# Hybrid attention encoder layer with gated branches and top-two mixture of experts

A Trainium2 kernel in Tile, and a series of changes to it. Each change is traced through the code, then its result is given.

The kernel normalises 512 tokens, runs attention branches with gated outputs, applies the output projection, and ends in a shared feed-forward block and 16 routed experts. TensorE does most products as three matmuls over a float32r high part and a low part, which `split` makes on ScalarE and VectorE. Most weights pass through rotating slots: `wstart` loads a raw `w0` tile on `nc.sync`, and `wsplit` turns it into a `w1` (high) and a `w2` (low) tile taken from the pools listed in `wps`. `region` traces the second half of the projection and the work from there to the experts token by token from `ORDER`, inside `tc.manual_schedule()`, so that part keeps the written order on each engine. Tile supplies all semaphores, and a slot is given again only after every reader of its earlier tile.

## The inputs

The reference program's inputs, by name, type and shape:

~~~text
x: float32 [1, 512, 1024]
positions: int32 [1, 512]
ln_in_g: float32 [1024]
ln_in_b: float32 [1024]
w_in: float32 [1, 1024, 8352]
b_gate: float32 [1, 3072]
lam_q1: float32 [1, 64]
lam_k1: float32 [1, 64]
lam_q2: float32 [1, 64]
lam_k2: float32 [1, 64]
diff_norm_g: float32 [1, 128]
mla_q_norm_g: float32 [1, 384]
mla_kv_norm_g: float32 [1, 256]
w_mla_qb: float32 [1, 384, 768]
w_mla_kvb: float32 [1, 256, 1024]
w_branch_a: float32 [1, 512, 1024]
w_branch_b: float32 [1, 512, 1024]
w_branch_c: float32 [1, 512, 1024]
w_out: float32 [1, 1024, 1024]
ln1_g: float32 [1, 1024]
ln1_b: float32 [1, 1024]
router_w: float32 [1024, 16]
router_bias: float32 [16]
w_exp_gate: float32 [1, 16, 1024, 256]
w_exp_up: float32 [1, 16, 1024, 256]
w_exp_down: float32 [1, 16, 256, 1024]
w_sh_gate: float32 [1, 1024, 256]
w_sh_up: float32 [1, 1024, 256]
w_sh_down: float32 [1, 256, 1024]
ln2_g: float32 [1, 1024]
ln2_b: float32 [1, 1024]
~~~

## The kernel

This version passes the check below. Parts that the changes do not touch are left out, as marked.

~~~python
import math
from contextlib import ExitStack
import concourse.bass as bass
import concourse.tile as tile
from concourse import mybir
from concourse._compat import with_exitstack
import concourse._compat as _compat
def _warn_once_fixed(msg, *args, **kwargs):
    pass
_compat.warn_once_per_call_stack = _warn_once_fixed
_compat.log.warn_once_per_call_stack = _warn_once_fixed
try:
    import concourse.bass as _b
    _b.log.warn_once_per_call_stack = _warn_once_fixed
except Exception:
    pass
F32 = mybir.dt.float32
FR = mybir.dt.float32r
BF = mybir.dt.bfloat16
I32 = mybir.dt.int32
AF = mybir.ActivationFunctionType
OP = mybir.AluOpType
AX = mybir.AxisListType
PSUM = bass.MemoryType.PSUM
DRAM = bass.MemoryType.DRAM
D = 1024
S = 512
NT = 4
KB = 8
NE = 16
NL = 2
CAP = 128
ALPHA = 2.0 ** 0.25
LAM_INIT = 0.8 - 0.6 * math.exp(-0.0)
WCH = 2048
NEG = -1e30
THETA = 500000.0
PLAN = "P0 P1 S0 A0 P2 S2 A1 P3 P4 S3 A2 P5 S5 A3 L0 L1 L2 N T Q0 H0 H1 Q1 H2 H3 Q2 H4 H5 Q3 H6 H7 P6 P7 S6 P8 S7 P9 C0 P10 S9 P11 S10 P12 C1 P13 S12 P14 S13 P15 C2 P16 S15 P17 S16 C3"
ORDER = ("P20 P30 P21 P31 a0 P22 g0 P32 a1 T0 g1 P23 R0 a2 T1 P33 b g2 w a3 R1 g3 T2 s0 G0 R2 q T3 R3 r f0 G1 h0 G2 k o0 "
         "i0 o1 i1 o2 i2 f1 h1 G3 f2 D0 h2 l f3 D1 h3 s1 D2 D3")
class Body:
    def __init__(self, ctx, tc, a, stop=None, dbg=None, cap=CAP):
        self.ctx, self.tc, self.nc, self.a = ctx, tc, tc.nc, a
        self.stop, self.dbg, self.cap = stop, dbg or {}, cap
        self.alt = 0
    def dump(self, name, ap):
        if name in self.dbg:
            self.nc.sync.dma_start(self.dbg[name], ap)
    def recip_sqrt(self, pool, v, eps, n):
        steps = self.recip_sqrt_steps(pool, v, eps, n)
        while True:
            try:
                next(steps)
            except StopIteration as r:
                return r.value
    def recip_sqrt_steps(self, pool, v, eps, n):
        nc = self.nc
        ve = pool.tile([128, n], F32, name="rs_v", bufs=4)
        y = pool.tile([128, n], F32, name="rs_y", bufs=4)
        t = pool.tile([128, n], F32, name="rs_t", bufs=4)
# ... lines 61 to 72 left out
    def mm3(self, out, lh, ll, rh, rl, start, stop):
        nc = self.nc
        nc.tensor.matmul(out, lh, rh, start=start, stop=False)
        nc.tensor.matmul(out, lh, rl, start=False, stop=False)
        nc.tensor.matmul(out, ll, rh, start=False, stop=stop)
    def slot_tile(self, kind):
        n = self.wn[kind]
        self.wn[kind] = (n + 1) % sum(b[kind] for _, *b in self.wps)
        for pool, *b in self.wps:
            if n < b[kind]:
                return pool.tile([128, self.wlen], FR if kind else F32, name=f"w{kind}", bufs=b[kind])
            n -= b[kind]
    def wpools(self, wlen, *pools):
        self.wlen, self.wps, self.wn = wlen, list(pools), [0, 0, 0]
    def wstart(self, src, n):
        raw = self.slot_tile(0)
        self.nc.sync.dma_start(raw[:, :n], src)
        return raw
    def wsplit(self, raw, n, steps=1):
        hi, lo = self.slot_tile(1), self.slot_tile(2)
        for i in range(0, n, n // steps):
            cs = slice(i, i + n // steps)
            self.split(hi[:, cs], lo[:, cs], raw[:, cs])
        return hi, lo
    def wload(self, src, n):
        return self.wsplit(self.wstart(src, n), n)
    def split(self, hi, lo, src):
        nc = self.nc
        nc.scalar.activation(hi, src, AF.Copy)
        nc.vector.tensor_sub(lo, src, hi.bitcast(F32))
    def evac(self, out, src):
        self.alt ^= 1
        if self.alt:
            self.nc.scalar.activation(out, src, AF.Copy)
        else:
            self.nc.vector.tensor_copy(out, src)
    def mm_bank(self):
        return self.ps.tile([128, 512], F32, name="mm", bufs=2)
    def tr_bank(self):
        return self.ps.tile([128, 512], F32, name="tr", bufs=2)
    def sc_bank(self):
        return self.ps.tile([128, 512], F32, name="sc", bufs=2)
    def pv_bank(self):
        return self.ps.tile([128, 512], F32, name="pv", bufs=1)
    def consts(self):
        nc, tc, ctx = self.nc, self.tc, self.ctx
        cp = self.cp = ctx.enter_context(tc.tile_pool(name="consts", bufs=1))
        self.wctx = ExitStack()
        self.wp = self.wctx.enter_context(tc.tile_pool(name="w", bufs=2))
        self.wpools(1024, (self.wp, 2, 3, 3))
        self.ps = ctx.enter_context(tc.tile_pool(name="psum", bufs=1, space=PSUM))
        self.dp = ctx.enter_context(tc.tile_pool(name="dram", bufs=1, space=DRAM))
        self.pos = cp.tile([128, NT], I32, name="pos")
        nc.gpsimd.dma_start(self.pos, self.a["positions"])
        self.inv = cp.tile([128, 24], F32, name="inv")
        nc.gpsimd.dma_start(self.inv, self.a["inv_freq"].to_broadcast([128, 24]))
        self.jp = cp.tile([128, 128], I32, name="jp")
        nc.gpsimd.iota(self.jp, pattern=[[1, 128]], base=0, channel_multiplier=-1)
        self.idf = cp.tile([128, 128], F32, name="idf")
        nc.vector.tensor_scalar(self.idf, self.jp, 0.0, None, op0=OP.is_equal)
        self.idr = cp.tile([128, 128], FR, name="idr")
        nc.vector.tensor_scalar(self.idr, self.jp, 0.0, None, op0=OP.is_equal)
    def rope_tables(self):
        nc, cp = self.nc, self.cp
        W = 24
        posf = cp.tile([128, NT], F32, name="posf")
# ... lines 139 to 141 left out
        for n in ("ang", "k", "kh", "kl", "t", "u", "cos", "sin"):
            f[n] = (cp if n in ("cos", "sin") else self.t0).tile([128, NT, W], F32, name="rp_" + n)
# ... lines 144 to 146 left out
        def rnd(out, src, scale):
            v.tensor_scalar(out, src, scale, None, op0=OP.mult)
            v.tensor_scalar(out, out, 12582912.0, None, op0=OP.add)
            v.tensor_scalar(out, out, -12582912.0, None, op0=OP.add)
# ... lines 151 to 156 left out
        for bits in (9, 21, 33):
            c = math.floor(rest * 2.0 ** bits) / 2.0 ** bits
            parts.append(c)
            rest -= c
        parts.append(rest)
        for c in parts:
            v.tensor_scalar(f["t"], f["kh"], 1024.0 * c, None, op0=OP.mult)
# ... lines 164 to 166 left out
        PI = 3.1415925
# ... lines 168 to 174 left out
    def masks(self):
        nc, cp = self.nc, self.cp
        dm = self.jp
        mk = cp.tile([128, 9, 128], BF, name="mk")
        ta = self.t0.tile([128, 128], F32, name="mk_a")
        tb = self.t0.tile([128, 128], F32, name="mk_b")
# ... lines 181 to 193 left out
        ki = self.t0.tile([128, 128], I32, name="mk_i")
# ... lines 195 to 197 left out
    def vectors(self):
        nc, cp, a = self.nc, self.cp, self.a
        def cols(name, n):
            t = cp.tile([128, n], F32, name="v_" + name)
            nc.gpsimd.dma_start(t, a[name])
            return t
# ... lines 204 to 209 left out
        lam = self.t0.tile([128, 4, 64], F32, name="lam")
        nc.gpsimd.dma_start(lam, a["lam"].to_broadcast([128, 256]))
        pr = self.t0.tile([128, 2, 64], F32, name="lam_p")
        nc.vector.tensor_mul(pr, lam[:, 0:4:2, :], lam[:, 1:4:2, :])
        sm = cp.tile([128, 2], F32, name="lam_s")
        nc.vector.reduce_sum(sm, pr, axis=AX.X)
        nc.scalar.activation(sm, sm, AF.Exp)
        self.nlam = cp.tile([128, 1], F32, name="nlam")
        nc.vector.tensor_sub(self.nlam, sm[:, 1:2], sm[:, 0:1])
        nc.vector.tensor_scalar(self.nlam, self.nlam, -LAM_INIT, None, op0=OP.add)
        self.ones = cp.tile([128, 128], F32, name="ones")
        nc.vector.memset(self.ones, 1.0 / 128)
        self.eps6 = cp.tile([128, 1], F32, name="eps6")
        nc.vector.memset(self.eps6, 1e-6)
    def ln_norm(self, pool, x, gb):
        nc = self.nc
        st = pool.tile([128, 2, 6], F32, name="ln_st", bufs=2)
        for i in range(2):
            nc.vector.bn_stats(st[:, i, :], x[:, i * 512:(i + 1) * 512])
        mv = pool.tile([128, 2], F32, name="ln_mv", bufs=2)
        nc.vector.bn_aggr(mv, st)
        rs = self.recip_sqrt(pool, mv[:, 1:2], 1e-5, 1)
        nm = pool.tile([128, 1], F32, name="ln_nm", bufs=2)
        nc.vector.scalar_tensor_tensor(nm, mv[:, 0:1], -1.0, rs, op0=OP.mult, op1=OP.mult)
# ... lines 234 to 246 left out
    def ln_in(self):
        nc, tc, a = self.nc, self.tc, self.a
        self.xctx = ExitStack()
        xp = self.xctx.enter_context(tc.tile_pool(name="xnT", bufs=1, side="right", reuse_waits="tile"))
        self.xh = xp.tile([128, KB, S], FR, name="xh")
        self.xl = xp.tile([128, KB, S], FR, name="xl")
        self.octx = ExitStack()
        self.op = self.octx.enter_context(tc.tile_pool(name="outs", bufs=1, side="right", reuse_waits="tile"))
        self.xn_dram = self.dp.tile([NT, 128, D], F32, name="xn_dram")
        with tc.tile_pool(name="ln0", bufs=1) as lp:
            xs = []
            xin = a["x"].rearrange("(i c) d -> c i d", c=NT)
            for c in range(NT):
                xt = lp.tile([128, D], F32, name="x_in", bufs=NT)
                nc.sync.dma_start(xt, xin[c])
                xs.append(xt)
            gb = lp.tile([128, 2, D], F32, name="gb")
# ... lines 264 to 269 left out
    def proj(self, src, ncols, use):
        n = 4 * ncols
        W = [[t[:, :n].rearrange("p (k n) -> p k n", k=4) for t in self.wload(src[:, i * n:(i + 1) * n], n)]
# ... lines 273 to 282 left out
    def rope(self, q, nh, off, half, coff):
# ... lines 284 to 289 left out
        t = [self.qp.tile([128, 128], F32, name=f"rt{i}", bufs=1)[:, :NT * nh * half]
# ... lines 291 to 297 left out
    def qf(self):
        return self.qp.tile([128, NT, 256], F32, name="qf", bufs=3)
    def T(self):
        return self.ap.tile([128, S], FR, name="T", bufs=16)
    def V(self):
        return self.ap.tile([128, 2, NT, 128], FR, name="V", bufs=4)
    def E(self):
        return self.ap.tile([128, 768], F32, name="e", bufs=4)
    def small(self, n, name):
        return self.ap.tile([128, n], F32, name=name, bufs=6)
    def stack_T(self, u, kind):
        nc = self.nc
        hl = self.ap.tile([128, NT, 3, 64], FR, name="hl", bufs=2)
# ... lines 311 to 328 left out
        def use(c2, p):
            if n_u:
                self.evac(qf[:, 2 * c2:2 * c2 + 2, :w], p[:, :, :w])
            for i, V in enumerate(v_tiles):
                sl = slice(w + 128 * i, w + 128 * (i + 1))
                self.split(V[:, 0, 2 * c2:2 * c2 + 2, :], V[:, 1, 2 * c2:2 * c2 + 2, :], p[:, :, sl])
# ... lines 335 to 339 left out
    def stacks(self, qf, kinds):
        return [self.stack_T(qf[:, :, u, :], k) for u, k in enumerate(kinds)]
    def softmax_exp(self, src, out, nmax, scale, rsum):
        nc = self.nc
        sm = self.small(1, "sm")
        nc.scalar.activation(out, src, AF.Exp, bias=nmax, scale=scale, accum_out=sm)
        nc.vector.reciprocal(rsum, sm)
    def pt_tiles(self):
        return (self.ap.tile([128, 1536], FR, name="pth", bufs=2), self.ap.tile([128, 1536], FR, name="ptl", bufs=2))
# ... lines 349 to 383 left out
    def kinds(self, n):
        return ("qqqk", "kk", "")[n % 3] if n >= 6 else "" if n % 3 == 1 else "qqkk"
# ... lines 386 to 426 left out
    def latent_proj(self, i):
        if i == 0:
            t = self.cq = self.qf()
        elif i == 1:
            t = self.cq2 = self.qf()[:, :, :128]
            self.kr = self.ap.tile([128, NT, 32], F32, name="kr", bufs=1)
        else:
            t = self.ckv = self.qf()
        def use(c2, p):
            cs = slice(2 * c2, 2 * c2 + 2)
            self.evac(t[:, cs], p[:, :, :t.shape[2]])
            if i == 1:
                self.evac(self.kr[:, cs], p[:, :, 128:160])
# ... lines 440 to 442 left out
    def latent_norm(self):
        nc = self.nc
        ss = self.ap.tile([128, 3, NT], F32, name="b_ss", bufs=1)
# ... lines 446 to 468 left out
    def b_proj(self, pr):
# ... lines 470 to 476 left out
        V = self.V()
# ... lines 478 to 534 left out
    def attn_c(self, h, q, k, Vs):
        nc = self.nc
        pv = self.pv_bank()
        for half in range(2):
# ... lines 539 to 541 left out
            for l in range(2):
# ... lines 543 to 548 left out
                for g in (1, 2):
                    for v in range(2):
                        nc.tensor.matmul(s1[:, (g - 1) * 128:g * 128], q[g][v][:, sl], k[g][0][:, sl],
                                         start=(v == 0), stop=(v == 1))
                e = self.E()
                mx = self.small(2, "mx2")
                nc.vector.tensor_tensor_reduce(out=e[:, :S], in0=s0, in1=self.mk[:, 3 - c:7 - c, :]
                                               .rearrange("p a b -> p (a b)"), scale=1.0, scalar=-3e38, op0=OP.add,
                                               op1=OP.max, accum_out=mx[:, 0:1])
                nc.vector.tensor_tensor_reduce(out=e[:, S:], in0=s1[:, :256], in1=self.mk[:, 7:9, :]
                                               .rearrange("p a b -> p (a b)"), scale=1.0, scalar=-3e38, op0=OP.add,
                                               op1=OP.max, accum_out=mx[:, 1:2])
# ... lines 561 to 569 left out
                ls = slice(l * 128, (l + 1) * 128)
                self.split(g12[0][:, :, ls], g12[1][:, :, ls], p[:, :256].rearrange("p (g n) -> p g n", g=2))
            hs = slice(half * 256, (half + 1) * 256)
            for kb in range(NT):
                self.mm3(pv[:, hs], Vs[0][:, 0, kb, :], Vs[0][:, 1, kb, :], g0[0][:, kb, :], g0[1][:, kb, :],
                         kb == 0, False)
            for l in range(2):
                c = 2 * half + l
                for g in (1, 2):
                    ls = slice(l * 128, (l + 1) * 128)
                    self.mm3(pv[:, c * 128:(c + 1) * 128], Vs[g][:, 0, c, :], Vs[g][:, 1, c, :],
                             g12[0][:, g - 1, ls], g12[1][:, g - 1, ls], False, l == 1 and g == 2)
        if h == 3:
            t = self.ap.tile([128, 1536], FR, name="pth", bufs=2)
            self.c3 = t[:, :S], t[:, S:2 * S]
            self.split(*self.c3, pv)
        else:
            o = self.E()[:, :S]
            nc.scalar.activation(o, pv, AF.Copy)
            nc.gpsimd.dma_start(self.out_dram[8 + h], o)
    def attention(self):
        tc = self.tc
        self.out_dram = self.dp.tile([12, 128, S], F32, name="out_dram")
        self.g_dram = self.dp.tile([3, 8, 2, 128, S], F32, name="g_dram")
        with tc.tile_pool(name="attn", bufs=1, reuse_waits="tile") as self.ap, \
                tc.tile_pool(name="qf", bufs=1, reuse_waits="tile") as self.qp:
# ... lines 596 to 601 left out
            self.last_branch()
        self.wctx.close()
        self.octx.close()
    def side_weights(self, src):
        raw = self.wp.tile([128, 1024], F32, name="graw", bufs=1)
        self.nc.sync.dma_start(raw, src)
        hi, lo = [self.wp.tile([128, 1024], FR, name=n, bufs=1) for n in ("ghi", "glo")]
        self.split(hi, lo, raw)
        return hi, lo
    def gm_bank(self):
        return self.ps.tile([128, 512], F32, name="gm", bufs=1)
    def gate(self, e, j):
        nc = self.nc
        n = 8 * e + j
        hi, lo = [t.rearrange("p (k n) -> p k n", k=KB) for t in self.side_weights(self.a["w_gate"][n])]
        p = self.gm_bank()
        for kb in range(KB):
            self.mm3(p, hi[:, kb], lo[:, kb], self.xh[:, kb], self.xl[:, kb], kb == 0, kb == KB - 1)
        t = self.ap.tile([128, S], F32, name="gt", bufs=2)
        nc.scalar.activation(t, p, AF.Tanh, scale=0.5, bias=self.hbg[:, n:n + 1])
        return t
    def store_gates(self, e):
        for j in range(8):
            self.nc.gpsimd.dma_start(self.g_dram[e, j, 0], self.gate(e, j))
    def branch_out(self, e, k):
        raw = self.ap.tile([128, S], F32, name="gt", bufs=2)
        self.nc.sync.dma_start(raw, self.out_dram[4 * e + k])
        hi, lo = [self.op.tile([128, S], FR, name=n, bufs=4) for n in ("och", "ocl")]
        self.split(hi, lo, raw)
        return hi, lo
    def branch_mm(self, p, j, w, outs, ks):
        cs = slice(j % 2 * 128, (j % 2 + 1) * 128)
        w = [t[:, :1024].rearrange("p (k n) -> p k n", k=4) for t in w]
        for k in ks:
            self.mm3(p, w[0][:, k, cs], w[1][:, k, cs], *outs[k], k == 0, k == 3)
    def gated(self, p, t, u=None):
        self.nc.vector.scalar_tensor_tensor(t, t, 1.0, p, op0=OP.add, op1=OP.mult)
        if u is not None:
            self.nc.gpsimd.tensor_add(t, t, u)
    def store_branch(self, e):
        nc = self.nc
        outs = [self.branch_out(e, k) for k in range(4)]
        for j in range(8):
            if j % 2 == 0:
                w = self.side_weights(self.a["w_br"][e, j // 2])
            t = self.ap.tile([128, S], F32, name="gt", bufs=2)
            nc.sync.dma_start(t, self.g_dram[e, j, 0])
            u = None
            if e:
                u = self.ap.tile([128, S], F32, name="gt", bufs=2)
                nc.sync.dma_start(u, self.g_dram[e, j, 1])
            p = self.gm_bank()
            self.branch_mm(p, j, w, outs, range(4))
            self.gated(p, t, u)
            nc.gpsimd.dma_start(self.g_dram[e + 1, j, 1], t)
    def last_branch(self):
        nc = self.nc
# ... lines 659 to 662 left out
        def begin(j):
            if j % 2 == 0:
                w[j // 2] = self.wload(self.a["w_br"][2, j // 2], 1024)
            if j % 4 < 3:
                t = self.qf().rearrange("p (i a) b -> p i (a b)", i=2)
                g[j] = t[:, 0], t[:, 1]
                (nc.sync if j < 3 else nc.scalar).dma_start(t, self.g_dram[2, j].rearrange("i p n -> p i n"))
            else:
                g[j] = [self.ap.tile([128, S], F32, name="gt", bufs=2) for _ in range(2)]
                for i in range(2):
                    nc.gpsimd.dma_start(g[j][i], self.g_dram[2, j, i])
            p[j] = banks[j]()
            self.branch_mm(p[j], j, w[j // 2], outs, range(3))
        for j in range(3):
# ... lines 677 to 687 left out
    def mix(self):
        nc, tc, a = self.nc, self.tc, self.a
        def pool(name, ctx=self.ctx, **kw):
            return ctx.enter_context(tc.tile_pool(name=name, bufs=1, reuse_waits="tile", **kw))
        self.lnp = pool("ln")
        self.xp = pool("xT")
        xp = pool("x1")
        self.x1 = [xp.tile([128, D], F32, name=f"x1{c}") for c in range(NT)]
        self.wp = pool("w2")
        self.wpools(WCH, (self.wp, 2, 5, 5))
        self.pctx = ExitStack()
        self.xp2 = pool("xT2", self.pctx)
        gctx = ExitStack()
        self.gb1 = pool("gb1", gctx, side="right").tile([128, 2, D], F32, name="gb1")
        with tc.manual_schedule():
            raw = [self.wstart(a["w_out"][q], WCH) for q in range(4)]
        for c in range(NT):
            nc.gpsimd.dma_start(self.x1[c], self.xn_dram[c])
        nc.gpsimd.dma_start(self.gb1, a["ln1"].to_broadcast([128, 2 * D]))
        W = {}
        self.st = [self.lnp.tile([128, 4, 6], F32, name=f"st{c}") for c in range(NT)]
        def wout(q):
            W[q] = [t.rearrange("p (k n) -> p k n", k=KB) for t in self.wsplit(raw[q], WCH, 1 if q else 4)]
        def part(q, c):
            p = self.mm_bank()
            sl = slice(c * 128, (c + 1) * 128)
            for kb in range(KB):
                self.mm3(p[:, :256], self.xh[:, kb, sl], self.xl[:, kb, sl], W[q][0][:, kb], W[q][1][:, kb], kb == 0,
                         kb == KB - 1)
            xs = self.x1[c][:, q * 256:(q + 1) * 256]
            nc.vector.scalar_tensor_tensor(xs, xs, ALPHA, p[:, :256], op0=OP.mult, op1=OP.add)
            nc.vector.bn_stats(self.st[c][:, q], xs)
        for q in range(2):
            wout(q)
            for c in range(NT):
                part(q, c)
        self.moe_consts()
        with tc.manual_schedule():
            wout(2)
            wout(3)
            self.region(part, gctx, pool)
    def region(self, part, gctx, pool):
        nc, a = self.nc, self.a
        shw, xT, ps, hs, hT, oh, ix = [], {}, {}, {}, {}, {}, {}
        self.xg, self.eraw, self.eW = {}, {}, {}
        raw = [self.wstart(a["w_sh"][k], WCH) for k in range(2)]
        shw += [self.wsplit(r, WCH) for r in raw]
        raw.append(self.wstart(a["w_sh"][2], WCH))
        shw.append(self.wsplit(raw[2], WCH))
        self.estart(0, range(2))
        for tok in ORDER.split():
            t, n = tok[0], int(tok[1:] or 0)
            if t == "P":
                part(n // 10, n % 10)
            elif t == "a":
                self.ln1_norm(n)
            elif t == "g":
                self.ln1_scale(n)
            elif t == "T":
                xT[n] = self.x_T(self.x1[n], self.xp if n < 2 else self.xp2)
            elif t == "R":
                nc.scalar.dma_start(self.x1_dram[n * 128:(n + 1) * 128], self.x1[n])
                self.ln1_logits(n, *xT[n])
            elif t == "b":
                gctx.close()
                self.xctx.close()
                self.ep = pool("ex", side="right")
                self.wps.insert(0, (self.ep, 3, 0, 0))
                self.wn[0] = 0
            elif t == "w":
                self.estart(0, range(2, 3))
                self.estart(1, range(2))
            elif t == "s":
                self.esplit(0, n)
            elif t == "G":
                ps[n] = self.ffn_in(*xT.pop(n), shw)
                if n == NT - 1:
                    self.pctx.close()
                    self.pctx = ExitStack()
                    self.yp = pool("ys")
                    self.wps.append((pool("pre", self.pctx), 1, 0, 0))
                    self.estart(1, range(2, 3))
                    self.estart(2, range(2))
            elif t == "f":
                hs[n] = self.ffn_act(ps.pop(n))
            elif t == "h":
                hT[n] = self.ffn_hT(hs.pop(n))
            elif t == "D":
                x = self.x1[n]
                def use(half, y):
                    xs = x[:, half * 512:(half + 1) * 512]
                    nc.vector.scalar_tensor_tensor(xs, xs, ALPHA, y, op0=OP.mult, op1=OP.add)
                self.ffn_out(hT.pop(n), shw[2], use)
            elif t == "q":
                self.route(range(3))
            elif t == "r":
                self.route(range(3, 4))
            elif t == "k":
                self.route_ranks()
            elif t == "o":
                oh[n] = self.gather_oh(n)
            elif t == "i":
                self.xg[n] = self.gather_rows(self.gather_ix(oh.pop(n)))
            elif t == "l":
                self.route_late()
            else:
                raise ValueError(tok)
    def estart(self, e, ks):
        self.eraw.setdefault(e, {}).update({k: self.wstart(self.a["w_exp"][e, k], WCH) for k in ks})
    def esplit(self, e, k):
        self.eW.setdefault(e, {})[k] = self.wsplit(self.eraw[e][k], WCH)
    def moe_consts(self):
        nc, a, rp = self.nc, self.a, self.lnp
        rw = rp.tile([128, KB, 16], F32, name="rw")
        nc.gpsimd.dma_start(rw, a["router_w"])
        self.rhl = rp.tile([128, KB, 32], FR, name="rhl")
        nc.vector.tensor_copy(self.rhl[:, :, 0:16], rw)
        nc.vector.tensor_sub(self.rhl[:, :, 16:32], rw, self.rhl[:, :, 0:16].bitcast(F32))
        self.rb = rp.tile([128, NE], F32, name="rb")
        nc.gpsimd.dma_start(self.rb, a["router_bias"].to_broadcast([128, NE]))
        self.lg = rp.tile([128, NT, NE], F32, name="lg")
        it = rp.tile([128, 128], I32, name="it")
        nc.gpsimd.iota(it, pattern=[[1, 128]], base=1, channel_multiplier=0)
        self.itf = rp.tile([128, 128], F32, name="itf")
        nc.gpsimd.tensor_copy(self.itf, it)
        self.Lm = rp.tile([128, 128], BF, name="Lm")
        nc.vector.tensor_scalar(self.Lm, self.jp, 0.0, None, op0=OP.is_gt)
        self.on = rp.tile([128, 128], BF, name="on")
        nc.vector.memset(self.on, 1.0)
        self.pw = rp.tile([128, NE], F32, name="pw")
        nc.vector.tensor_scalar(self.pw, self.itf[:, :NE], -1.0, NE + 1.0, op0=OP.mult, op1=OP.add)
        self.eb = rp.tile([128, NE], F32, name="eb")
        nc.vector.tensor_scalar(self.eb, self.itf[:, :NE], float(CAP), -float(CAP), op0=OP.mult, op1=OP.add)
        self.tk = rp.tile([128, NT, 2], BF, name="tk")
        pi = rp.tile([128, 1], I32, name="pi")
        nc.gpsimd.iota(pi, pattern=[[0, 1]], base=0, channel_multiplier=1)
        for c in range(NT):
            nc.vector.tensor_copy(self.tk[:, c, 0:1], pi)
            nc.vector.memset(self.tk[:, c, 1:2], 128.0 * c)
        self.x1_dram = self.dp.tile([S, D], F32, name="x1_dram")
        self.ys_dram = self.dp.tile([(NE - NL) * CAP, D], F32, name="ys_dram")
    def ln1_norm(self, c):
        nc, x = self.nc, self.x1[c]
        mv = self.lnp.tile([128, 2], F32, name="ln_mv", bufs=2)
        nc.vector.bn_aggr(mv, self.st[c])
        rs = self.recip_sqrt(self.lnp, mv[:, 1:2], 1e-5, 1)
        nm = self.lnp.tile([128, 1], F32, name="ln_nm", bufs=2)
# ... lines 835 to 838 left out
    def ln1_scale(self, c):
        nc, x, gb = self.nc, self.x1[c], self.gb1
        for i in range(2):
            cs = slice(i * 512, (i + 1) * 512)
            nc.vector.tensor_mul(x[:, cs], x[:, cs], gb[:, 0, cs])
            (nc.vector if c == NT - 1 else nc.gpsimd).tensor_add(x[:, cs], x[:, cs], gb[:, 1, cs])
    def ln1_logits(self, c, xh, xl):
        nc = self.nc
        p = self.pv_bank()
        for kb in range(KB):
            nc.tensor.matmul(p[:, :32], xh[:, kb], self.rhl[:, kb], start=(kb == 0), stop=False)
            nc.tensor.matmul(p[:, :16], xl[:, kb], self.rhl[:, kb, 0:16], start=False, stop=(kb == KB - 1))
        t = self.lnp.tile([128, NE], F32, name="lgt", bufs=2)
        nc.vector.tensor_copy(t, p[:, 16:32])
        nc.vector.tensor_add(self.lg[:, c], p[:, 0:16], t)
    def route(self, tiles):
        nc, v = self.nc, self.nc.vector
        n = len(tiles)
        ts = slice(tiles[0], tiles[0] + n)
        new = self.lnp.tile
        def R(*sh):
            self.cnt = getattr(self, "cnt", 0) + 1
            return new([128, *sh], F32, name=f"r{self.cnt}")
        if tiles[0] == 0:
            for k in ("rs", "o1", "o2", "sel"):
                setattr(self, k, new([128, NT, NE], BF if k == "sel" else F32, name="r_" + k))
        s, o1, o2 = [t[:, ts] for t in (self.rs, self.o1, self.o2)]
        b = R(n, NE)
        nc.scalar.activation(s, self.lg[:, ts], AF.Exp, scale=-1.0)
        v.tensor_scalar(s, s, 1.0, None, op0=OP.add)
        v.reciprocal(s, s)
        v.tensor_add(b, s, self.rb[:, None, :].to_broadcast([128, n, NE]))
        g = b.rearrange("p c (g k) -> p (c g) k", k=4)
        P = R(4 * n, 6)
        v.tensor_add(P[:, :, 0:2], g[:, :, 0:2], g[:, :, 2:4])
        v.tensor_add(P[:, :, 2:5], g[:, :, 0:3], g[:, :, 1:4])
        v.tensor_add(P[:, :, 5], g[:, :, 0], g[:, :, 3])
        gs, pen = R(n, 4), R(n, 4)
        v.reduce_max(gs.rearrange("p c g -> p (c g)"), P, axis=AX.X)
        def first_max(o, src, m, op=OP.is_equal, scale=None):
            sh = list(src.shape)
            w = self.pw[:, None, :sh[2]].to_broadcast(sh)
            mx = R(n)
            if n == 1:
                v.reduce_max(mx, src, axis=AX.X)
                v.scalar_tensor_tensor(o[:, 0], src[:, 0], mx, self.pw[:, :sh[2]], op0=OP.is_equal, op1=OP.mult)
                v.reduce_max(mx, o, axis=AX.X)
                v.tensor_scalar(o[:, 0], o[:, 0], mx, scale, op0=op, op1=OP.mult if scale else OP.bypass)
                return
            v.reduce_max(mx, src, axis=AX.X)
            v.tensor_tensor(o, src, mx[:, :, None].to_broadcast(sh), op=OP.is_equal)
            v.tensor_tensor(o, o, w, op=OP.mult)
            v.reduce_max(mx, o, axis=AX.X)
            v.tensor_tensor(o, o, mx[:, :, None].to_broadcast(sh), op=op)
            if scale:
                v.tensor_scalar(o, o, scale, None, op0=OP.mult)
        first_max(pen, gs, None, OP.not_equal, -1e30)
        v.tensor_tensor(g, g, pen.rearrange("p c g -> p (c g)")[:, :, None].to_broadcast([128, 4 * n, 4]), op=OP.add)
        first_max(o1, b, None)
        v.scalar_tensor_tensor(b, o1, -3e30, b, op0=OP.mult, op1=OP.add)
        first_max(o2, b, None)
        v.tensor_add(self.sel[:, ts], o1, o2)
    def route_ranks(self):
        nc, v, sel = self.nc, self.nc.vector, self.sel
        p = self.pv_bank()
        for c in range(NT):
            o = p[:, c * NE:(c + 1) * NE]
            for k in range(c):
                nc.tensor.matmul(o, self.on, sel[:, k], start=(k == 0), stop=False)
            nc.tensor.matmul(o, self.Lm, sel[:, c], start=(c == 0), stop=True)
        for k in range(NT):
            nc.tensor.matmul(p[:, 64:64 + NE], self.on, sel[:, k], start=(k == 0), stop=(k == NT - 1))
        self.rkm = self.lnp.tile([128, NT, NE], F32, name="r_rkm")
        v.scalar_tensor_tensor(self.rkm.rearrange("p a b -> p (a b)"), p[:, :64], 1.0,
                               sel.rearrange("p a b -> p (a b)"), op0=OP.add, op1=OP.mult)
        self.rk = self.lnp.tile([128, 5, NE], F32, name="r_rk")
        nc.scalar.activation(self.rk.rearrange("p a b -> p (a b)"), p[:, :80], AF.Copy)
    def route_late(self):
        nc, v = self.nc, self.nc.vector
        rk, s, o1, o2 = self.rk[:, :NT], self.rs, self.o1, self.o2
        def R(*sh, dt=F32):
            self.cnt += 1
            return self.lnp.tile([128, *sh], dt, name=f"r{self.cnt}")
        ok, se, u = R(NT, NE), R(NT, NE), R(NT, NE)
        v.tensor_scalar(ok, rk, float(self.cap), None, op0=OP.is_lt)
        far = R(NT, NE)
        v.tensor_copy(far, ok)
        v.memset(far[:, :, NE - NL:], 0.0)
        v.tensor_add(se, rk, self.eb[:, None, :].to_broadcast([128, NT, NE]))
        v.tensor_mul(se, se, far)
        w = [R(NT), R(NT)]
        self.slot = []
        for k, o in enumerate((o1, o2)):
            v.tensor_mul(u, o, s)
            v.reduce_sum(w[k], u, axis=AX.X)
            v.tensor_mul(u, o, se)
            f, i = R(NT), R(NT, dt=I32)
            v.reduce_sum(f, u, axis=AX.X)
            v.tensor_copy(i, f)
            self.slot.append(i)
        tot = R(NT)
        v.tensor_add(tot, w[0], w[1])
        v.reciprocal(tot, tot)
        self.w = []
        self.wlast = R(NL, NT)
        for k, o in enumerate((o1, o2)):
            v.tensor_mul(w[k], w[k], tot)
            l = self.wlast if k == 0 else R(NL, NT)
            lt = l.rearrange("p e c -> p c e")
            v.tensor_mul(lt, o[:, :, NE - NL:], ok[:, :, NE - NL:])
            v.tensor_tensor(lt, lt, w[k][:, :, None].to_broadcast([128, NT, NL]), op=OP.mult)
            if k:
                v.tensor_add(self.wlast, self.wlast, l)
            v.tensor_mul(u, o, far)
            f = R(NT)
            v.reduce_sum(f, u, axis=AX.X)
            v.tensor_mul(f, f, w[k])
            self.w.append(f)
        over = R(NE, NT)
        v.tensor_scalar(ok, ok, -1.0, 1.0, op0=OP.mult, op1=OP.add)
        ov = over.rearrange("p e c -> p c e")
        for k, o in enumerate((o1, o2)):
            v.tensor_mul(u, o, ok)
            v.tensor_tensor(u, u, w[k][:, :, None].to_broadcast([128, NT, NE]), op=OP.mult)
            if k == 0:
                v.tensor_copy(ov, u)
            else:
                v.tensor_add(ov, ov, u)
        self.over_dram = self.dp.tile([NE, 128, NT], F32, name="over_dram")
        nc.gpsimd.dma_start(self.over_dram.rearrange("e p c -> p e c"), over)
        m, self.most = R(1), R(1, dt=I32)
        v.reduce_max(m, self.rk[:, 4], axis=AX.X)
        v.tensor_copy(self.most, m)
    def gather_oh(self, e):
        oh = self.ep.tile([128, NT, 128], BF, name="ohx", bufs=2)
        self.nc.vector.tensor_tensor(oh, self.itf[:, None, :].to_broadcast([128, NT, 128]),
                                     self.rkm[:, :, e, None].to_broadcast([128, NT, 128]), op=OP.is_equal)
        return oh
    def gather_ix(self, oh):
        p = self.pv_bank()
        for c in range(NT):
            self.nc.tensor.matmul(p[:, :2], oh[:, c], self.tk[:, c], start=(c == 0), stop=(c == NT - 1))
        return p
    def gather_rows(self, p):
        nc = self.nc
        f = self.ep.tile([128, 1], F32, name="ixf", bufs=3)
        nc.vector.reduce_sum(f, p[:, :2], axis=AX.X)
        ix = self.ep.tile([128, 1], I32, name="ix", bufs=3)
        nc.vector.tensor_copy(ix, f)
        xg = self.ep.tile([128, D], F32, name="xg", bufs=3)
# ... lines 989 to 991 left out
    def x_T(self, x, pool=None):
        xh, xl = [(pool or self.xp).tile([128, KB, 128], FR, name=n, bufs=2) for n in ("xgh", "xgl")]
        self.to_T(x, 0, xh, xl)
        return xh, xl
    def ffn_in(self, xh, xl, W):
        p = self.mm_bank()
        for kb in range(KB):
            w = [t.rearrange("p (k n) -> p k n", k=4) for t in W[kb // 4]]
            self.mm3(p, xh[:, kb], xl[:, kb], w[0][:, kb % 4], w[1][:, kb % 4], kb == 0, kb == KB - 1)
        return p
    def ffn_act(self, p):
        nc = self.nc
        h = self.xp.tile([128, 256], F32, name="h", bufs=2)
        nc.scalar.activation(h, p[:, :256], AF.Silu)
        nc.vector.tensor_mul(h, h, p[:, 256:])
        return h
    def ffn_hT(self, h):
# ... lines 1009 to 1012 left out
        hh = self.xp.tile([128, 2, 128], FR, name="hh", bufs=3)
        hl = self.xp.tile([128, 2, 128], FR, name="hl", bufs=3)
        self.split(hh, hl, t[:, :256].rearrange("p (a b) -> p a b", a=2))
        return hh, hl
    def ffn_out(self, hT, w, use):
        w = [t.rearrange("p (k n) -> p k n", k=2) for t in w]
        for half in range(2):
            y = self.sc_bank()
            cs = slice(half * 512, (half + 1) * 512)
            for k in range(2):
                self.mm3(y, hT[0][:, k], hT[1][:, k], w[0][:, k, cs], w[1][:, k, cs], k == 0, k == 1)
            use(half, y)
    def ffn(self, xh, xl, W, use):
        self.ffn_out(self.ffn_hT(self.ffn_act(self.ffn_in(xh, xl, W))), W[2], use)
    def ffn_weights(self, src):
        return [self.wload(src[i], WCH) for i in range(3)]
    def overflow(self):
        nc, a = self.nc, self.a
        with self.tc.For_i(0, NE, 1) as e:
            g = self.ep.tile([128, NT], F32, name="over_g", bufs=1)
            nc.sync.dma_start(g, self.over_dram[bass.ds(e, 1)].rearrange("e p c -> p (e c)"))
            W = self.ffn_weights([a["w_exp"][bass.ds(e, 1), i].rearrange("e p n -> p (e n)") for i in range(3)])
            for c in range(NT):
                x = self.ep.tile([128, D], F32, name="xg", bufs=3)
                nc.sync.dma_start(x, self.x1_dram[c * 128:(c + 1) * 128])
                xh, xl = self.x_T(x)
                def use(half, y):
                    xs = self.x1[c][:, half * 512:(half + 1) * 512]
                    nc.vector.scalar_tensor_tensor(xs, y, g[:, c:c + 1], xs, op0=OP.mult, op1=OP.add)
                self.ffn(xh, xl, W, use)
    def experts(self):
        nc = self.nc
        xg, W, split = self.xg, self.eW, self.esplit
        xT, hT = {}, {}
        self.yl, self.ohT = {}, {}
        def out(e):
            if e >= NE - NL:
                t = self.slot_tile(2)
                self.yl[e] = (t[:, :D], t[:, D:])
                def use(half, y):
                    cs = slice(half * 512, (half + 1) * 512)
                    self.split(self.yl[e][0][:, cs], self.yl[e][1][:, cs], y)
            else:
                ys = self.yp.tile([128, D], F32, name="ys", bufs=2)
                def use(half, y):
                    nc.scalar.activation(ys[:, half * 512:(half + 1) * 512], y, AF.Copy)
            self.ffn_out(hT.pop(e), W[e][2], use)
            if e < NE - NL:
                nc.gpsimd.dma_start(self.ys_dram[e * CAP:(e + 1) * CAP], ys)
        xT[0] = self.x_T(xg.pop(0))
        for e in range(NE):
            nxt = e + 1 if e + 1 < NE else None
            oh = None
            if e + 2 < NE:
                self.estart(e + 2, range(0 if e else 2, 3))
            p = self.ffn_in(*xT.pop(e), W[e])
            split(e, 2)
            if nxt:
                split(nxt, 0)
            if e + 3 < NE:
                oh = self.gather_oh(e + 3)
            if e == 10:
                while len(self.wps) > 2:
                    self.wps.pop()
                self.wn[0] %= sum(b[0] for _, *b in self.wps)
                self.pctx.close()
                self.ep2 = self.ctx.enter_context(self.tc.tile_pool(name="ex2", bufs=1, reuse_waits="tile"))
            late = e + 3 - NL if NE <= e + 3 < NE + NL else None
            if late is not None:
                oh = self.last_oh(late)
            h = self.ffn_act(p)
            if nxt:
                xT[nxt] = self.x_T(xg.pop(nxt))
            if e:
                out(e - 1)
            if nxt is None:
                rows = self.back()
            hT[e] = self.ffn_hT(h)
            if late is not None:
                self.last_T(late, oh)
            elif oh is not None:
                oh = self.gather_ix(oh)
            if nxt:
                split(nxt, 1)
            if oh is not None and late is None:
                xg[e + 3] = self.gather_rows(oh)
        self.combine(rows, range(2))
# ... lines 1100 to 1102 left out
    def back(self):
        rows = []
        for c in range(NT):
            ys = self.slot_tile(0 if c < 3 else 1).bitcast(F32).rearrange("p (k n) -> p k n", k=2)
            for k in range(2):
                self.nc.gpsimd.indirect_dma_start(
                    out=ys[:, k], out_offset=None, in_=self.ys_dram,
                    in_offset=bass.IndirectOffsetOnAxis(ap=self.slot[k][:, c:c + 1], axis=0))
            rows.append(ys)
        return rows
    def combine(self, rows, tiles):
# ... lines 1114 to 1123 left out
    def last_oh(self, e):
        nc = self.nc
        w = self.ep2.tile([128, NT, 128], F32, name="ohw", bufs=1)
# ... lines 1127 to 1130 left out
    def last_T(self, e, w):
# ... lines 1132 to 1134 left out
        self.ohT[e] = [self.ep2.tile([128, S], FR, name=f"oh{k}{e}") for k in "hl"]
        self.split(*self.ohT[e], p)
    def to_tokens(self, c, half):
        y = (self.mm_bank() if half else self.sc_bank()) if c else self.pv_bank() if half else self.gm_bank()
        ts, cs = slice(c * 128, (c + 1) * 128), slice(half * 512, (half + 1) * 512)
        for e in range(NE - NL, NE):
            oh, ys = self.ohT[e], self.yl[e]
            self.mm3(y, oh[0][:, ts], oh[1][:, ts], ys[0][:, cs], ys[1][:, cs], e == NE - NL, e == NE - 1)
        return y
    def ln2(self, gb):
# ... lines 1145 to 1147 left out
        for c in range(NT + 1):
            small, big = chain.get(c - 1, iter(())), scale.get(c - 2, iter(()))
            if c < NT:
                st = self.lnp.tile([128, 2, 6], F32, name="ln_st", bufs=2)
# ... lines 1152 to 1154 left out
            for half in range(2):
                if c < NT:
                    cs = slice(half * 512, (half + 1) * 512)
                    y = self.yt.pop((c, half), None)
                    nc.vector.tensor_add(x[:, cs], x[:, cs], self.to_tokens(c, half) if y is None else y)
                    self.step(small, 2)
# ... lines 1161 to 1169 left out
    def step(self, ops, n):
        for _ in range(n):
            next(ops, None)
    def ln_chain(self, x, st):
        nc = self.nc
        mv = self.lnp.tile([128, 2], F32, name="ln_mv", bufs=2)
# ... lines 1176 to 1178 left out
        nm = self.lnp.tile([128, 1], F32, name="ln_nm", bufs=2)
# ... lines 1180 to 1183 left out
    def ln_scale(self, x, gb, out, last):
        nc = self.nc
        for i in range(2):
# ... lines 1187 to 1189 left out
            if last:
                nc.sync.dma_start(out[:, cs], x[:, cs])
            if i == 0:
                yield
        if not last:
            nc.sync.dma_start(out, x)
    def moe(self):
# ... lines 1197 to 1208 left out
def hybrid_encoder_kernel(ctx: ExitStack, tc: tile.TileContext, a, stop=None, dbg=None, cap=CAP):
    b = Body(ctx, tc, a, stop, dbg, cap)
    b.consts()
    with tc.tile_pool(name="t0", bufs=1) as b.t0:
# ... lines 1213 to 1230 left out
    def blk(*parts):
        b = np.concatenate([w[:, :, o:o + n] for o, n in parts], axis=2)
        return b.transpose(1, 0, 2).reshape(128, -1)
# ... lines 1234 to 1264 left out
    def gated(g, u, d):
        n = g.shape[0]
        gu = np.concatenate([g, u], axis=2).reshape(n, 2, 4, 128, 512).transpose(0, 1, 3, 2, 4).reshape(n, 2, 128, WCH)
        d = d.reshape(n, 1, 2, 128, D).transpose(0, 1, 3, 2, 4).reshape(n, 1, 128, WCH)
        return np.concatenate([gu, d], axis=1)
# ... lines 1270 to 1272 left out
def kernel(**inputs):
# ... lines 1274 to 1278 left out
    for name, v in layout(inputs).items():
        arrays[f"in_{name}"] = v
        aps[name] = nc.dram_tensor(f"in_{name}", v.shape, mybir.dt.from_np(v.dtype), kind="ExternalInput").ap()
    aps["out"] = nc.dram_tensor("out_0", (S, D), F32, kind="ExternalOutput").ap()
# ... lines 1283 to 1287 left out
~~~

## The check

Each version is built for the chip and then run in the instruction-level simulator with its race detector on. The run must end, and the outputs must be finite and agree with the reference within bounds. A version can fail by a data race (a PSUM bank conflict among them), a semaphore race, a deadlock, NaN or inf, wrong values, a read of memory that it has not written, or a refusal by the build. The simulator fills memory that was never written with NaN and refuses most reads of bytes that still belong to an earlier tile. Tile gives a tile its slot at its first write; tiles of one tag take their slots in the order in which the code first writes them, while other ready work may be reordered; a deadlock over slots is found when the kernel is built.

## Change 1, to the kernel above

~~~diff
--- before.py
+++ after.py
@@ -36,8 +36,9 @@
 NEG = -1e30
 THETA = 500000.0
 PLAN = "P0 P1 S0 A0 P2 S2 A1 P3 P4 S3 A2 P5 S5 A3 L0 L1 L2 N T Q0 H0 H1 Q1 H2 H3 Q2 H4 H5 Q3 H6 H7 P6 P7 S6 P8 S7 P9 C0 P10 S9 P11 S10 P12 C1 P13 S12 P14 S13 P15 C2 P16 S15 P17 S16 C3"
-ORDER = ("P20 P30 P21 P31 a0 P22 g0 P32 a1 T0 g1 P23 R0 a2 T1 P33 b g2 w a3 R1 g3 T2 s0 G0 R2 q T3 R3 r f0 G1 h0 G2 k o0 "
-         "i0 o1 i1 o2 i2 f1 h1 G3 f2 D0 h2 l f3 D1 h3 s1 D2 D3")
+ORDER = ("u0 u1 P20 P21 P30 a0 P22 g0 P31 u2 a1 P23 g1 P32 s0 T0 a2 P33 b g2 R0 T1 R1 a3 T2 g3 c R2 T3 q R3 "
+         "G0 r s1 f0 G1 h0 k o0 i0 o1 i1 o2 i2 G2 f1 h1 f2 G3 h2 D0 f3 D1")
+AFTER = {0: "h3 D2 D3 l"}
 class Body:
     def __init__(self, ctx, tc, a, stop=None, dbg=None, cap=CAP):
         self.ctx, self.tc, self.nc, self.a = ctx, tc, tc.nc, a
@@ -698,7 +699,7 @@
         self.pctx = ExitStack()
         self.xp2 = pool("xT2", self.pctx)
         gctx = ExitStack()
-        self.gb1 = pool("gb1", gctx, side="right").tile([128, 2, D], F32, name="gb1")
+        self.gb1 = pool("gb1", gctx).tile([128, 2, D], F32, name="gb1")
         with tc.manual_schedule():
             raw = [self.wstart(a["w_out"][q], WCH) for q in range(4)]
         for c in range(NT):
@@ -717,26 +718,24 @@
             xs = self.x1[c][:, q * 256:(q + 1) * 256]
             nc.vector.scalar_tensor_tensor(xs, xs, ALPHA, p[:, :256], op0=OP.mult, op1=OP.add)
             nc.vector.bn_stats(self.st[c][:, q], xs)
-        for q in range(2):
-            wout(q)
-            for c in range(NT):
-                part(q, c)
+        wout(0)
+        wout(1)
+        for c in range(NT):
+            part(0, c)
+        wout(2)
+        for c in range(NT):
+            part(1, c)
+        wout(3)
         self.moe_consts()
         with tc.manual_schedule():
-            wout(2)
-            wout(3)
             self.region(part, gctx, pool)
     def region(self, part, gctx, pool):
         nc, a = self.nc, self.a
         shw, xT, ps, hs, hT, oh, ix = [], {}, {}, {}, {}, {}, {}
         self.xg, self.eraw, self.eW = {}, {}, {}
-        raw = [self.wstart(a["w_sh"][k], WCH) for k in range(2)]
-        shw += [self.wsplit(r, WCH) for r in raw]
-        raw.append(self.wstart(a["w_sh"][2], WCH))
-        shw.append(self.wsplit(raw[2], WCH))
+        raw = [self.wstart(a["w_sh"][k], WCH) for k in range(3)]
         self.estart(0, range(2))
-        for tok in ORDER.split():
-            t, n = tok[0], int(tok[1:] or 0)
+        def token(t, n):
             if t == "P":
                 part(n // 10, n % 10)
             elif t == "a":
@@ -749,14 +748,16 @@
                 nc.scalar.dma_start(self.x1_dram[n * 128:(n + 1) * 128], self.x1[n])
                 self.ln1_logits(n, *xT[n])
             elif t == "b":
-                gctx.close()
                 self.xctx.close()
-                self.ep = pool("ex", side="right")
-                self.wps.insert(0, (self.ep, 3, 0, 0))
+                self.wps.insert(0, (pool("exw", side="right"), 3, 0, 0))
                 self.wn[0] = 0
-            elif t == "w":
                 self.estart(0, range(2, 3))
                 self.estart(1, range(2))
+            elif t == "c":
+                gctx.close()
+                self.ep = pool("ex", side="right")
+            elif t == "u":
+                shw.append(self.wsplit(raw[n], WCH))
             elif t == "s":
                 self.esplit(0, n)
             elif t == "G":
@@ -779,9 +780,9 @@
                     nc.vector.scalar_tensor_tensor(xs, xs, ALPHA, y, op0=OP.mult, op1=OP.add)
                 self.ffn_out(hT.pop(n), shw[2], use)
             elif t == "q":
-                self.route(range(3))
+                self.route(range(2))
             elif t == "r":
-                self.route(range(3, 4))
+                self.route(range(2, 4))
             elif t == "k":
                 self.route_ranks()
             elif t == "o":
@@ -791,7 +792,14 @@
             elif t == "l":
                 self.route_late()
             else:
-                raise ValueError(tok)
+                raise ValueError(t)
+        self.region_step = token
+        self.run(ORDER)
+    def run(self, order):
+        for s in order.split():
+            self.token(s[0], int(s[1:] or 0))
+    def token(self, t, n):
+        self.region_step(t, n)
     def estart(self, e, ks):
         self.eraw.setdefault(e, {}).update({k: self.wstart(self.a["w_exp"][e, k], WCH) for k in ks})
     def esplit(self, e, k):
@@ -1066,6 +1074,7 @@
             if e + 2 < NE:
                 self.estart(e + 2, range(0 if e else 2, 3))
             p = self.ffn_in(*xT.pop(e), W[e])
+            self.run(AFTER.get(e, ""))
             split(e, 2)
             if nxt:
                 split(nxt, 0)
~~~

The change rewrites ORDER, defers the shared-weight splits to `u` tokens, moves gb1 to the left side, opens exw and ex separately, routes tiles two by two, and runs AFTER inside `experts`. Two things are to be checked: whether every `wsplit` in the new order takes w1 and w2 slots whose readers come earlier, and whether h3, D2, D3 and l after expert 0's `ffn_in` precede all that depends on them.

Pool `w2` has five slots for high tiles and five for low ones, and the splits fill them in the order `wout(0)` to `wout(3)`, `u0`, `u1`, `u2`, `s0`, `s1`. The first five find empty slots. `u1` takes those of `W[0]`, read by the four `part(0, c)`, and `u2` those of `W[1]`, read by `part(1, c)`; both loops stand before `region`. `s0` takes those of `W[2]` and follows `P23`, its last reader; `s1` takes those of `W[3]` and follows `P33`. Every split finds its readers ahead of it.

`h3` reads the `h` that `f3` made inside `ORDER`, and `D0` has freed one of the three `hh` and `hl` slots. After `AFTER` come `split(0, 2)`, `split(1, 0)` and `split(1, 1)`, which need three slots; the last readers of the three shared weights are `G3`, `G3` and `D3`, all earlier. `l` reads what `q`, `r` and `k` made, while `gather_oh` needs only `rkm` from `k`, and `back` reads `self.slot` at expert 15. All four tokens precede their dependents.

Verdict: it passes the check.

Result: the version passed the check.

## Change 2, to the kernel above

~~~diff
--- before.py
+++ after.py
@@ -706,9 +706,9 @@
         nc.gpsimd.dma_start(self.gb1, a["ln1"].to_broadcast([128, 2 * D]))
         W = {}
         self.st = [self.lnp.tile([128, 4, 6], F32, name=f"st{c}") for c in range(NT)]
-        def wout(q):
-            W[q] = [t.rearrange("p (k n) -> p k n", k=KB) for t in self.wsplit(raw[q], WCH, 1 if q else 4)]
         def part(q, c):
+            if q not in W:
+                W[q] = [t.rearrange("p (k n) -> p k n", k=KB) for t in self.wsplit(raw[q], WCH, 1 if q else 4)]
             p = self.mm_bank()
             sl = slice(c * 128, (c + 1) * 128)
             for kb in range(KB):
@@ -718,13 +718,10 @@
             nc.vector.scalar_tensor_tensor(xs, xs, ALPHA, p[:, :256], op0=OP.mult, op1=OP.add)
             nc.vector.bn_stats(self.st[c][:, q], xs)
         for q in range(2):
-            wout(q)
             for c in range(NT):
                 part(q, c)
         self.moe_consts()
         with tc.manual_schedule():
-            wout(2)
-            wout(3)
             self.region(part, gctx, pool)
     def region(self, part, gctx, pool):
         nc, a = self.nc, self.a
@@ -764,10 +761,9 @@
                 if n == NT - 1:
                     self.pctx.close()
                     self.pctx = ExitStack()
-                    self.yp = pool("ys")
-                    self.wps.append((pool("pre", self.pctx), 1, 0, 0))
+                    self.wps.append((pool("pre", self.pctx), 2, 0, 0))
                     self.estart(1, range(2, 3))
-                    self.estart(2, range(2))
+                    self.estart(2, range(3))
             elif t == "f":
                 hs[n] = self.ffn_act(ps.pop(n))
             elif t == "h":
@@ -1053,28 +1049,27 @@
                     cs = slice(half * 512, (half + 1) * 512)
                     self.split(self.yl[e][0][:, cs], self.yl[e][1][:, cs], y)
             else:
-                ys = self.yp.tile([128, D], F32, name="ys", bufs=2)
+                ys = self.ep2.tile([128, D], F32, name="ys", bufs=2)
                 def use(half, y):
                     nc.scalar.activation(ys[:, half * 512:(half + 1) * 512], y, AF.Copy)
             self.ffn_out(hT.pop(e), W[e][2], use)
             if e < NE - NL:
                 nc.gpsimd.dma_start(self.ys_dram[e * CAP:(e + 1) * CAP], ys)
+        self.wps.pop()
+        self.wn[0] = 0
         xT[0] = self.x_T(xg.pop(0))
         for e in range(NE):
             nxt = e + 1 if e + 1 < NE else None
             oh = None
-            if e + 2 < NE:
-                self.estart(e + 2, range(0 if e else 2, 3))
+            if e and e + 2 < NE:
+                self.estart(e + 2, range(3))
             p = self.ffn_in(*xT.pop(e), W[e])
             split(e, 2)
             if nxt:
                 split(nxt, 0)
             if e + 3 < NE:
                 oh = self.gather_oh(e + 3)
-            if e == 10:
-                while len(self.wps) > 2:
-                    self.wps.pop()
-                self.wn[0] %= sum(b[0] for _, *b in self.wps)
+            if e == 1:
                 self.pctx.close()
                 self.ep2 = self.ctx.enter_context(self.tc.tile_pool(name="ex2", bufs=1, reuse_waits="tile"))
             late = e + 3 - NL if NE <= e + 3 < NE + NL else None
~~~

The change makes `part` split each output-projection weight at first use, gives pre a second buffer, and moves ys into ep2, opened at expert 1. Two things are to be checked: whether the w0 slots of `raw[2]` and `raw[3]` are freed without waiting on the shared-weight splits now traced ahead of them, and whether ys can be written while expert 2's pre tiles await `split`.

Pool `w2` has two `w0` slots. `raw[0]` and `raw[1]` are split at `part(0, 0)` and `part(1, 0)`, and `raw[2]` and `raw[3]` then hold both slots. Their splits now wait for `P20` and `P30`, behind the three `wsplit` calls on `a["w_sh"]` at the top of `region`. The `w1` tiles are therefore first written in the order `W[0]`, `W[1]`, shared 0, shared 1, shared 2, `W[2]`, `W[3]`.

The load of `a["w_sh"][0]` waits for `raw[2]` or `raw[3]` to be split. Those splits write the sixth and seventh `w1` tiles, which may not precede the third. The third is shared 0's high tile, copied by `split` from the very load that waits. The circle is closed with zero free slots.

At expert 1, `pctx.close()` gives pre's bytes to `ex2`, and `out(0)` writes `ys` ahead of `split(2, 1)` and expert 2's `split(2, 2)`, which would free them. Taken in the written order that is a second fault, but expert 1's loads stand behind the blocked one on `nc.sync`, so the first is met first.

Verdict: it deadlocks.

Result: the version deadlocked.

~~~text
DeadlockException: Deadlock detected!
Tile w0_8149 (needed by I-8150, InstDMACopy from kernel.py::89) is waiting for a slot of tag 'w0' (without tag= or offset=, a tile's tag is its name) of pool 'w2' (bufs=2); all of that tag's slots are held by w0_7870, w0_7872.
If the tiles on a line above must be live at the same time, raise bufs= for their tag or give some of them another tag.
  line 1278, in kernel: with tile.TileContext(nc, schedule_with_timeline_sim=True) as tc:
~~~

## Change 3, on top of change 1

~~~diff
--- before.py
+++ after.py
@@ -120,7 +120,7 @@
         cp = self.cp = ctx.enter_context(tc.tile_pool(name="consts", bufs=1))
         self.wctx = ExitStack()
         self.wp = self.wctx.enter_context(tc.tile_pool(name="w", bufs=2))
-        self.wpools(1024, (self.wp, 2, 3, 3))
+        self.wpools(1024, (self.wp, 2, 3, 3, 0))
         self.ps = ctx.enter_context(tc.tile_pool(name="psum", bufs=1, space=PSUM))
         self.dp = ctx.enter_context(tc.tile_pool(name="dram", bufs=1, space=DRAM))
         self.pos = cp.tile([128, NT], I32, name="pos")
@@ -667,11 +667,11 @@
             if j % 4 < 3:
                 t = self.qf().rearrange("p (i a) b -> p i (a b)", i=2)
                 g[j] = t[:, 0], t[:, 1]
-                (nc.sync if j < 3 else nc.scalar).dma_start(t, self.g_dram[2, j].rearrange("i p n -> p i n"))
+                nc.sync.dma_start(t, self.g_dram[2, j].rearrange("i p n -> p i n"))
             else:
                 g[j] = [self.ap.tile([128, S], F32, name="gt", bufs=2) for _ in range(2)]
                 for i in range(2):
-                    nc.gpsimd.dma_start(g[j][i], self.g_dram[2, j, i])
+                    nc.sync.dma_start(g[j][i], self.g_dram[2, j, i])
             p[j] = banks[j]()
             self.branch_mm(p[j], j, w[j // 2], outs, range(3))
         for j in range(3):
@@ -695,7 +695,8 @@
         xp = pool("x1")
         self.x1 = [xp.tile([128, D], F32, name=f"x1{c}") for c in range(NT)]
         self.wp = pool("w2")
-        self.wpools(WCH, (self.wp, 2, 5, 5))
+        self.wpools(WCH, (self.wp, 3, 4, 4, 1))
+        self.yp = pool("ys")
         self.pctx = ExitStack()
         self.xp2 = pool("xT2", self.pctx)
         gctx = ExitStack()
~~~

The change gives w2 three raw and four hi and lo buffers, lengthens two `wpools` tuples, moves `last_branch` loads to `nc.sync`, and opens a ys pool in `mix`. Two things are to be checked: whether the ys pools opened in `mix` and `region` fit SBUF together, and whether u2, s0 and s1 find w1 and w2 slots whose last readers precede them in ORDER.

The ys pool from `mix` loses its name when `G3` runs `self.yp = pool("ys")`, and `out`, which draws `ys`, runs only later, so the first pool holds no tile. `w2` falls from 12 tiles of 8 KiB to 11. Space is not short.

With four high slots `u0` and `u1` take those of `W[0]` and `W[1]`. `u2` takes `W[2]`'s with `P23` still behind it, and `s0` takes `W[3]`'s with `P33` behind it; those matmuls read nothing these splits write. At `s1` the four holders are `u0`, `u1`, `u2` and `s0`. The first two are read up to `G3`, the third by `D0` to `D3`, the fourth by expert 0.

So `s1` waits for `G3`. `G2` needs one of two `mm` banks, and `G0`'s is freed only by `f0`. `f0`'s Silu stands behind `s1` on ScalarE, in a manual schedule and a queue the Trainium skill's PSUM page calls strict FIFO. `G3` follows `G2`: the circle closes. On `nc.sync`, `G3`'s third load, expert 2's second weight, finds three `w0` slots held, one by the raw tile `s1` never splits.

Verdict: it deadlocks.

Result: the version deadlocked.

~~~text
DeadlockException: Deadlock detected!
Tile w0_8914 (needed by I-8915, InstDMACopy from kernel.py::90) is waiting for a slot of tag 'w0' (without tag= or offset=, a tile's tag is its name) of pool 'w2' (bufs=3); all of that tag's slots are held by w0_8168, w0_8910, w0_8912.
Tile w1_8737 (needed by I-8739, InstActivation from kernel.py::102) is waiting for a slot of tag 'w1' (without tag= or offset=, a tile's tag is its name) of pool 'w2' (bufs=4); all of that tag's slots are held by w1_8170, w1_8174, w1_8332, w1_8409.
If the tiles on a line above must be live at the same time, raise bufs= for their tag or give some of them another tag.
  line 1293, in kernel: with tile.TileContext(nc, schedule_with_timeline_sim=True) as tc:
~~~
